# A change to a kernel

A Trainium2 kernel in Tile. Each change is traced through the code before it is run; then its result is given, and at the end why.

## The inputs

From the reference program:

~~~python
D_MODEL = 1024
BATCH = 1
SEQ = 512
DEPTH = 1
N_META = 16
EPS = 1e-6
DA_HEADS = 4
DA_HEAD_DIM = 64
DA_V_DIM = 2 * DA_HEAD_DIM
DA_WIDTH = DA_HEADS * DA_V_DIM
ROPE_THETA = 500000.0
ROPE_DIM = DA_HEAD_DIM // 4
Q_BLOCK = 128
GLA_HEADS = 4
GLA_DK = 64
GLA_DV = 128
GLA_WIDTH = GLA_HEADS * GLA_DV
GLA_GATE_RANK = 16
GLA_TAU = 16.0
GLA_CHUNK = 64
MIX_WIDTH = DA_WIDTH + GLA_WIDTH
IN_SIZES = (DA_HEADS * 2 * DA_HEAD_DIM, DA_HEADS * 2 * DA_HEAD_DIM, DA_WIDTH, GLA_HEADS * GLA_DK, GLA_HEADS * GLA_DK, GLA_WIDTH, GLA_WIDTH, GLA_GATE_RANK, GLA_GATE_RANK)
IN_WIDTH = sum(IN_SIZES)
PEER_HEADS = 8
PEER_NKEYS = 128
PEER_EXPERTS = PEER_NKEYS * PEER_NKEYS
PEER_KEY_DIM = 128
PEER_TOPK = 16
PEER_BLOCK = 256
kernel_name = 'hymba_diffattn_gla_peer_encoder'
_drawn_inputs = setup_inputs
def setup_inputs(seed: int = 0) -> dict:
    key = jax.random.key(seed)
    ks = jax.random.split(key, 24)
    nrm = lambda k, shape, s: jax.random.normal(k, shape, jnp.float32) * s
    gain = lambda k, shape: 1.0 + 0.02 * jax.random.normal(k, shape, jnp.float32)
    return {
        'x': nrm(ks[0], (BATCH, SEQ, D_MODEL), 1.0),
        'meta_tokens': nrm(ks[1], (N_META, D_MODEL), 1.0),
        'ln1_w': gain(ks[2], (DEPTH, D_MODEL)),
        'w_in': nrm(ks[3], (DEPTH, D_MODEL, IN_WIDTH), D_MODEL ** -0.5),
        'da_lambda_q1': nrm(ks[4], (DEPTH, DA_HEAD_DIM), 0.1),
        'da_lambda_k1': nrm(ks[5], (DEPTH, DA_HEAD_DIM), 0.1),
        'da_lambda_q2': nrm(ks[6], (DEPTH, DA_HEAD_DIM), 0.1),
        'da_lambda_k2': nrm(ks[7], (DEPTH, DA_HEAD_DIM), 0.1),
        'da_subln_w': gain(ks[8], (DEPTH, DA_V_DIM)),
        'gla_gate_w2_f': nrm(ks[9], (DEPTH, GLA_GATE_RANK, GLA_HEADS * GLA_DK), GLA_GATE_RANK ** -0.5),
        'gla_gate_b_f': nrm(ks[10], (DEPTH, GLA_HEADS * GLA_DK), 0.1),
        'gla_gate_w2_b': nrm(ks[11], (DEPTH, GLA_GATE_RANK, GLA_HEADS * GLA_DK), GLA_GATE_RANK ** -0.5),
        'gla_gate_b_b': nrm(ks[12], (DEPTH, GLA_HEADS * GLA_DK), 0.1),
        'gla_norm_w': gain(ks[13], (DEPTH, GLA_DV)),
        'w_out': nrm(ks[14], (DEPTH, MIX_WIDTH, D_MODEL), MIX_WIDTH ** -0.5),
        'ln2_w': gain(ks[15], (DEPTH, D_MODEL)),
        'peer_w_q': nrm(ks[16], (DEPTH, D_MODEL, PEER_HEADS * 2 * PEER_KEY_DIM), D_MODEL ** -0.5),
        'peer_sub_keys': nrm(ks[17], (DEPTH, PEER_HEADS, 2, PEER_NKEYS, PEER_KEY_DIM), PEER_KEY_DIM ** -0.5),
        'peer_u': nrm(ks[18], (DEPTH, PEER_EXPERTS, D_MODEL), D_MODEL ** -0.5),
        'peer_v': nrm(ks[19], (DEPTH, PEER_EXPERTS, D_MODEL), PEER_HEADS ** -0.5),
        'final_norm_w': gain(ks[20], (D_MODEL,)),
    }
def setup_inputs(seed=0):
    import zlib
    import numpy as np
    out = dict(_drawn_inputs(seed))
    spreads = {}
    factors = {'da_subln_w': 31.382,
     'gla_gate_b_f': 2.972,
     'gla_gate_b_b': 3.164,
     'gla_norm_w': 44.652,
     'final_norm_w': 25.839,
     'ln2_w': 18.465}
    for name, (base, spread) in spreads.items():
        noise = np.random.default_rng([zlib.crc32(name.encode()), seed]).standard_normal(out[name].shape)
        drawn = base * np.exp(spread * noise) if base else spread * noise
        out[name] = jnp.asarray(drawn.astype(out[name].dtype))
    for name, factor in factors.items():
        out[name] = (out[name] * factor).astype(out[name].dtype)
    return out
~~~

## The kernel

This version passes the check below. Parts that the changes do not touch are left out, as marked.

~~~python
import math
from contextlib import ExitStack
import numpy as np
import concourse.bass as bass
import concourse.tile as tile
from concourse import mybir
F32 = mybir.dt.float32
F32R = mybir.dt.float32r
F16 = mybir.dt.float16
BF = mybir.dt.bfloat16
I32 = mybir.dt.int32
I16 = mybir.dt.int16
U32 = mybir.dt.uint32
AF = mybir.ActivationFunctionType
ALU = mybir.AluOpType
AX = mybir.AxisListType
SYNC = mybir.DependencyInfo(mybir.DependencyClass.Sync, mybir.DependencyReason.DATA)
PSUM = bass.MemoryType.PSUM
DRAM = bass.MemoryType.DRAM
P = 128
D = 1024
KD = D // P
T = 512
NT = T // P
NM = 16
TM = T + NM
EPS = 1e-6
H = 4
LAM0 = 0.2
PH = 8
NK = 128
TOPK = 16
NE = NK * NK
LEVELS = [64, 32, 16, 8, 4, 2, 1]
ND = T - P
GS = 2.0 ** 14
SB = 3
AHEAD = 2
LAG = 4
GP = 0
GA = 5
NSTG = 2
ET = 3
VR = 5
VG = 6
RA = 0.9
RV = 0.5
RUV = 2.8
LA = 72
NCAND = 80
G1 = 8
ATAG = "aagp"
BL = 32
OB = 8
def _emit(ctx, tc, I, out, dbg=None, stop=None):
    nc = tc.nc
    dbg = dbg or {}
    def dump(name, src):
        if name in dbg:
            nc.sync.dma_start(out=dbg[name], in_=src)
    cst = ctx.enter_context(tc.tile_pool(name="cst", bufs=1))
    stm = ctx.enter_context(tc.tile_pool(name="stm", bufs=3))
    big = ctx.enter_context(tc.tile_pool(name="big", bufs=1))
    drm = ctx.enter_context(tc.tile_pool(name="drm", bufs=1, space=DRAM))
    psum = {}
    def bank(shape=(P, 512), tag="a"):
        pool, bufs = psum[tag]
        return pool.tile(list(shape), F32, name="bank" + tag, tag="bank" + tag, bufs=bufs)
    def load_c(name, shape, dt=F32):
        t_ = cst.tile(list(shape), dt, name=name)
        nc.sync.dma_start(out=t_, in_=I[name])
        return t_
    def load_b(name, n):
        t_ = cst.tile([P, n], F32, name=name)
        nc.sync.dma_start(out=t_, in_=I[name].to_broadcast([P, n]))
        return t_
    def stream(src, bufs=SB, eng=None):
        raw = stm.tile([P, 1024], F32, name="raw", tag="raw", bufs=3)
        nc.sync.dma_start(out=raw, in_=src)
        hi = stm.tile([P, 1024], F32R, name="hi", tag="hi", bufs=bufs)
        nc.scalar.copy(hi, raw)
        lo = stm.tile([P, 1024], F32R, name="lo", tag="lo", bufs=bufs)
        (eng or nc.vector).tensor_sub(lo, raw, hi.bitcast(F32))
        return hi, lo
    plan, ready = [], []
    def nxt():
        while plan and len(ready) < AHEAD + 1:
            ready.append(stream(*plan.pop(0)))
        return ready.pop(0)
    def mm3(o, ah, al, bh, bl, start, stop):
        nc.tensor.matmul(o, lhsT=ah, rhs=bh, start=start, stop=False)
        nc.tensor.matmul(o, lhsT=ah, rhs=bl, start=False, stop=False)
        return nc.tensor.matmul(o, lhsT=al, rhs=bh, start=False, stop=stop)
    def split(hi, lo, src):
        nc.scalar.copy(hi, src)
        nc.vector.tensor_sub(lo, src, hi.bitcast(F32))
    def rstd(dst, ss, n):
        nc.scalar.activation(dst, ss, AF.Ln, scale=1.0 / n, bias=eps[:dst.shape[0]])
        nc.scalar.activation(dst, dst, AF.Exp, scale=-0.5)
        nc.vector.tensor_scalar(ss, ss, 1.0 / n, EPS, op0=ALU.mult, op1=ALU.add)
        nc.vector.tensor_mul(ss, ss, dst)
        nc.vector.tensor_mul(ss, ss, dst)
        nc.vector.tensor_scalar(ss, ss, -0.5, 1.5, op0=ALU.mult, op1=ALU.add)
        nc.vector.tensor_mul(dst, dst, ss)
    nc.scalar.preload_act_table_set("natural_log_exp_and_others")
    ident = load_c("ident", [P, P])
    eps = cst.tile([P, 1], F32, name="eps")
    nc.vector.memset(eps, EPS)
    hn0 = cst.tile([P, D], F32, name="hn0")
    acc0 = cst.tile([P, D], F32, name="acc0")
    idx = cst.tile([P, NK], I32, name="idx")
    sact = cst.tile([P, NK], F32, name="sact")
    gate0 = cst.tile([P, PH, TOPK], F32, name="gate0")
    ln2 = cst.tile([P, KD], F32, name="ln2")
    nc.sync.dma_start(out=ln2, in_=I["ln2"])
    io16 = cst.tile([P, TOPK], F32, name="io16")
    nc.sync.dma_start(out=io16, in_=I["iota"][:, :TOPK].to_broadcast([P, TOPK]))
    act_hi = big.tile([P, KD, TM], F32R, name="act_hi", tag="act_hi")
    act_lo = big.tile([P, KD, TM], F32R, name="act_lo", tag="act_lo")
    hT_d = drm.tile([P, KD, ND], F32, name="hT_d")
    W_d = drm.tile([P, ND // BL, NK, BL], F32, name="W_d")
    A_d = drm.tile([P, NK, ND], F32, name="A_d")
    front = ExitStack()
    psf = front.enter_context(tc.tile_pool(name="psf", bufs=1, space=PSUM))
    psum.update(a=(psf, 4), g=(psf, 2), p=(psf, 2))
    f1 = front.enter_context(tc.tile_pool(name="f1", bufs=1))
    f2 = front.enter_context(tc.tile_pool(name="f2", bufs=2))
    def te(name, shape, dt=F32):
        return f2.tile(list(shape), dt, name=name, tag="te", bufs=3)
    def tg(name, shape, dt=F32):
        return f2.tile(list(shape), dt, name=name, tag="tg", bufs=7)
    def tq(name, shape, dt=F32):
        return f2.tile(list(shape), dt, name=name, tag="tq", bufs=4)
    def fx(name, shape, tag, dt=F32):
        return f1.tile(list(shape), dt, name=name, tag=tag)
    def top16(a, ai, sc):
        nc.vector.max(a[:, 0:8], sc)
        nc.vector.max_index(ai[:, 0:8], a[:, 0:8], sc)
        nc.vector.match_replace(sc, a[:, 0:8], sc, -3.0e38)
        nc.vector.max(a[:, 8:16], sc)
        nc.vector.max_index(ai[:, 8:16], a[:, 8:16], sc)
    def topk2(tsv_, tiv_, sm, cand, tf, eq, zs):
        ts_ = tsv_.rearrange("p (h c) r -> p h c r", c=2)
        ti_ = tiv_.rearrange("p (h c) r -> p h c r", c=2)
        nc.vector.tensor_copy(tf, ti_)
        nc.vector.tensor_add(cand[:, :, 0:16], ts_[:, :, 1, :], ts_[:, :, 0, 0:1].to_broadcast([P, PH, 16]))
        nc.vector.tensor_add(cand[:, :, 16:72].rearrange("p h (a b) -> p h a b", b=8),
                             ts_[:, :, 1, None, 0:8].to_broadcast([P, PH, 7, 8]),
                             ts_[:, :, 0, 1:8, None].to_broadcast([P, PH, 7, 8]))
        nc.vector.tensor_add(cand[:, :, 72:80], ts_[:, :, 0, 8:16], ts_[:, :, 1, 0:1].to_broadcast([P, PH, 8]))
        bsv = sm("bsv")
        bp = sm("bp", U32)
        for h in range(PH):
            top16(bsv[:, h, :], bp[:, h, :], cand[:, h, :])
        gate = sm("gate")
        nc.vector.tensor_sub(gate, bsv, bsv[:, :, 0:1].to_broadcast([P, PH, TOPK]))
        nc.scalar.activation(gate, gate, AF.Exp)
# ... lines 158 to 176 left out
        for j, pos in enumerate((rf, cf)):
# ... lines 178 to 185 left out
            res.append(o)
        return gate, res[0], res[1]
    anchors = []
    GB = 32
    def gather(src, hk):
        r = gat[0]()
        g = nc.gpsimd.indirect_dma_start(out=r, out_offset=None, in_=src,
                                         in_offset=bass.IndirectOffsetOnAxis(ap=idx[:, hk:hk + 1], axis=0))
        if len(anchors) > 2:
            tc.add_manual_dep(g.ins, anchors[-3], SYNC, reason="pace")
        return r
    pend = []
    lag = [LAG]
    def use():
        half, hk, r = pend.pop(0)
        if half:
            nc.vector.scalar_tensor_tensor(acc0, r, sact[:, hk:hk + 1], acc0, op0=ALU.mult, op1=ALU.add)
            return
        nc.vector.tensor_tensor_reduce(r, r, hn0, scale=1.0, scalar=0.0, op0=ALU.mult, op1=ALU.add,
                                       accum_out=sact[:, hk:hk + 1])
        if hk % GB == GB - 1:
            w = slice(hk + 1 - GB, hk + 1)
            nc.scalar.activation(sact[:, w], sact[:, w], AF.Gelu)
            nc.vector.tensor_mul(sact[:, w], sact[:, w], gate0.rearrange("p h r -> p (h r)")[:, w])
    def flush():
        while pend:
            use()
    def sparse():
        for half in range(2):
            for hk in range(NK):
                if len(pend) > lag[0]:
                    use()
                pend.append((half, hk, gather(I["uv"[half]], hk)))
                yield
        flush()
# ... lines 221 to 225 left out
    for t in range(1, NT + 1):
        r = P if t < NT else NM
        nc.sync.dma_start(out=xt_[t][:r], in_=I["x"][t * P:(t + 1) * P, :] if t < NT else I["meta"])
    for t in range(NT + 1):
        r = P if t < NT else NM
        xt = xt_[t]
        ss = f2.tile([P, 1], F32, name="ss")
        xn = te("xn", [P, D])
        nc.scalar.activation(xn[:r], xt[:r], AF.Square, accum_out=ss[:r])
        rs = f2.tile([P, 1], F32, name="rs")
        rstd(rs[:r], ss[:r], D)
        nc.vector.scalar_tensor_tensor(xn[:r], xt[:r], rs[:r], ln1[:r], op0=ALU.mult, op1=ALU.mult)
        for hf in range(2):
            b = bank((P, 4, P))
            for k in range(4):
                kk = hf * 4 + k
# ... lines 242 to 248 left out
    rot = f1.tile([P, P], F32, name="rot")
# ... lines 250 to 255 left out
    def gemm_t(m, meta):
        hi, lo = nxt()
        hi = hi.rearrange("p (k m) -> p k m", m=P)
        lo = lo.rearrange("p (k m) -> p k m", m=P)
        b = bank(tag="g")
        bm = bank(tag="g") if meta else None
        for k in range(KD):
            mm3(b[:m], hi[:, k, :m], lo[:, k, :m], act_hi[:, k, :T], act_lo[:, k, :T], k == 0, k == KD - 1)
            if meta:
                mm3(bm[:m, :NM], hi[:, k, :m], lo[:, k, :m], act_hi[:, k, T:], act_lo[:, k, T:], k == 0, k == KD - 1)
        return b, bm
    def proj_rope(c, meta, name):
        n = TM if meta else T
        b, bm = gemm_t(P, meta)
        raw = tq("rraw", [P, TM])
        nc.scalar.copy(raw[:, :T], b)
        if meta:
            nc.scalar.copy(raw[:, T:], bm[:, :NM])
        br = bank(tag="p")
        nc.tensor.matmul(br, lhsT=rot, rhs=raw[:, :T], start=True, stop=True)
        if meta:
            brm = bank(tag="p")
            nc.tensor.matmul(brm[:, :NM], lhsT=rot, rhs=raw[:, T:], start=True, stop=True)
        dst = f1.tile([P, n], F32, name=name)
        nc.vector.tensor_mul(dst[:, :T], br, rops[:, :T])
        if meta:
            nc.vector.tensor_mul(dst[:, T:], brm[:, :NM], rops[:, T:])
        nc.gpsimd.tensor_mul(raw[:, :n], raw[:, :n], ropc[:, :n])
        nc.vector.tensor_add(dst, dst, raw[:, :n])
        return dst
    def proj_half(c0, n, evac):
        parts = [nxt() for c in range(2)]
        for t in range(n):
            r = P if t < NT else NM
            cols = slice(t * P, t * P + r)
            b = bank(tag="g")
            for k in range(KD):
                hi, lo = parts[k // 4]
                w = slice((k % 4) * 256, (k % 4) * 256 + 256)
                mm3(b[:r, :256], act_hi[:, k, cols], act_lo[:, k, cols], hi[:, w], lo[:, w], k == 0, k == KD - 1)
            evac(t, r, b[:r, :256])
    lam4 = fx("lam4", [P, 4, 64], "S0")
    nc.sync.dma_start(out=lam4.rearrange("p a b -> p (a b)"), in_=I["lam"].to_broadcast([P, 256]))
    lsum = f1.tile([P, 2], F32, name="lsum")
    ljunk = fx("ljunk", [P, 64], "S1")
    for j in range(2):
        nc.vector.tensor_tensor_reduce(ljunk, lam4[:, 2 * j, :], lam4[:, 2 * j + 1, :], scale=1.0, scalar=0.0,
                                       op0=ALU.mult, op1=ALU.add, accum_out=lsum[:, j:j + 1])
    nc.scalar.activation(lsum, lsum, AF.Exp)
    nlam = f1.tile([P, 1], F32, name="nlam")
    nc.vector.tensor_sub(nlam, lsum[:, 1:2], lsum[:, 0:1])
    nc.vector.tensor_scalar(nlam, nlam, -LAM0, None, op0=ALU.add)
    subw = f1.tile([P, P], F32, name="subw")
    nc.sync.dma_start(out=subw, in_=I["subln"].to_broadcast([P, P]))
    nc.vector.tensor_scalar(subw, subw, 1.0 - LAM0, None, op0=ALU.mult)
    glan = f1.tile([P, P], F32, name="glan")
    nc.sync.dma_start(out=glan, in_=I["glan"].to_broadcast([P, P]))
    mixa = fx("mixa", [P, 4, T], "mixa")
    mixb = fx("mixb", [P, 4, T], "mixb")
    def attn_meta():
        smeta = tg("smeta", [P, 2, NT, H, NM])
        for c in range(2):
            rows = slice(64 * c, 64 * c + 64)
            b = bank((P, NT, H, NM))
            for qt in range(NT):
                for h in range(H):
                    nc.tensor.matmul(b[:, qt, h, :], lhsT=qT[h][rows, qt * P:(qt + 1) * P], rhs=kT[h][rows, T:],
                                     start=True, stop=True)
            nc.scalar.copy(smeta[:, c], b)
        return smeta
    def attn_unit(qt, h, da, tag="a"):
        qc = slice(qt * P, (qt + 1) * P)
        s = [bank(tag=tag), bank(tag=tag)]
        sm = smeta[:, :, qt, h, :]
        for c in range(2):
            rows = slice(64 * c, 64 * c + 64)
            nc.tensor.matmul(s[c], lhsT=qT[h][rows, qc], rhs=kT[h][rows, :T], start=True, stop=True)
        mx = f2.tile([P, 4], F32, name="mx")
        for c in range(2):
            nc.vector.tensor_reduce(mx[:, c:c + 1], s[c], axis=AX.X, op=ALU.max)
        nc.vector.tensor_reduce(mx[:, 2:4], sm, axis=AX.X, op=ALU.max)
        nb = f2.tile([P, 2], F32, name="nb")
        nc.vector.tensor_max(nb, mx[:, 0:2], mx[:, 2:4])
        nc.vector.tensor_scalar(nb, nb, -0.125, None, op0=ALU.mult)
        pr = te("pr", [P, 2, TM])
        z = f2.tile([P, 4], F32, name="zz")
        for c in range(2):
            nc.scalar.activation(pr[:, c, :T], s[c], AF.Exp, bias=nb[:, c:c + 1], scale=0.125,
                                 accum_out=z[:, c:c + 1])
            nc.scalar.activation(pr[:, c, T:], sm[:, c, :], AF.Exp, bias=nb[:, c:c + 1], scale=0.125,
                                 accum_out=z[:, 2 + c:3 + c])
        zt = f2.tile([P, 2], F32, name="zt")
        nc.vector.tensor_add(zt, z[:, 0:2], z[:, 2:4])
        rz = f2.tile([P, 2], F32, name="rz")
        nc.vector.reciprocal(rz, zt)
        sf = f2.tile([P, 1], F32, name="sf")
        nc.vector.scalar_tensor_tensor(sf, zt[:, 0:1], nlam, rz[:, 1:2], op0=ALU.mult, op1=ALU.mult)
        nc.vector.scalar_tensor_tensor(pr[:, 0, :], pr[:, 1, :], sf, pr[:, 0, :], op0=ALU.mult, op1=ALU.add)
        bt = s[0].rearrange("p (t n) -> p t n", n=P)
        btm = s[1][:, :P]
        bo = s[1][:, P:2 * P]
        for t in range(NT):
            nc.tensor.transpose(out=bt[:, t, :], in_=pr[:, 0, t * P:(t + 1) * P], identity=ident)
        nc.tensor.transpose(out=btm[:NM, :P], in_=pr[:, 0, T:], identity=ident)
        aT = tg("aT", [P, 5, P])
        nc.scalar.copy(aT[:, :4, :], bt)
        nc.vector.tensor_copy(aT[:NM, 4, :], btm[:NM, :P])
        for t in range(NT + 1):
            r = P if t < NT else NM
            nc.tensor.matmul(bo, lhsT=aT[:r, t, :], rhs=vN[t][:r, h * P:(h + 1) * P], start=(t == 0), stop=(t == NT))
        nc.scalar.activation(da[:, h, :], bo, AF.Copy, scale=rz[:, 0:1])
    def attn_fin(qt, da):
        ss = f2.tile([P, H], F32, name="ss4")
        y = tg("dy", [P, H, P])
        for h in range(H):
            nc.vector.tensor_tensor_reduce(y[:, h, :], da[:, h, :], da[:, h, :], scale=1.0, scalar=0.0,
                                           op0=ALU.mult, op1=ALU.add, accum_out=ss[:, h:h + 1])
        rs = f2.tile([P, H], F32, name="rs4")
        rstd(rs, ss, P)
        for h in range(H):
            nc.vector.scalar_tensor_tensor(y[:, h, :], da[:, h, :], rs[:, h:h + 1], subw, op0=ALU.mult, op1=ALU.mult)
        dump(f"da{qt}", y)
        b = bank((P, H, P))
        for h in range(H):
            nc.tensor.transpose(out=b[:, h, :], in_=y[:, h, :], identity=ident)
        nc.scalar.copy(mixa[:, :, qt * P:(qt + 1) * P], b)
    w2 = tg("w2", [32, 512])
    nc.sync.dma_start(out=w2, in_=I["w2"])
    gb = f1.tile([P, 4], F32, name="gb")
    nc.sync.dma_start(out=gb, in_=I["gb"])
    msk = f1.tile([P, len(LEVELS), P], I16, name="msk")
    nc.sync.dma_start(out=msk, in_=I["msk"])
    ones = f1.tile([P, P + 1], F32, name="ones")
    nc.vector.memset(ones, 1.0)
    zT = tg("zT", [32, TM])
    b, bm = gemm_t(32, True)
    nc.scalar.copy(zT[:, :T], b[:32])
    nc.scalar.copy(zT[:, T:], bm[:32, :NM])
    def proj_g(c, meta, scale, name):
        b, bm = gemm_t(P, meta)
        o = f1.tile([P, TM if meta else T], F32, name=name)
        nc.scalar.activation(o[:, :T], b, AF.Copy, scale=scale)
        if meta:
            nc.scalar.activation(o[:, T:], bm[:, :NM], AF.Copy, scale=scale)
        return o
    gk = [proj_g(8 + c, True, 1.0, f"gk{c}") for c in range(2)]
    gq = [proj_g(10 + c, False, 0.125, f"gq{c}") for c in range(2)]
    def proj_gv(pair):
        gv = fx(f"gv{pair}", [P, NT + 1, 256], "gvs")
        def ev(t, r, b):
            nc.scalar.copy(gv[:r, t, :], b)
        proj_half(4 + 2 * pair, NT + 1, ev)
        return gv
    def proj_gr(pair):
        gr = fx(f"gr{pair}", [P, NT, 256], "grs")
        def ev(t, r, b):
            e = tq("sil", [P, 2, 256])
            nc.scalar.activation(e[:, 0], b, AF.Exp, scale=-1.0)
            nc.vector.tensor_scalar(e[:, 0], e[:, 0], 1.0, None, op0=ALU.add)
            nc.vector.reciprocal(e[:, 0], e[:, 0])
            nc.vector.tensor_mul(e[:, 1], e[:, 0], b)
            nc.gpsimd.tensor_mul(gr[:, t, :].rearrange("p (h v) -> p h v", h=2),
                                 e[:, 1].rearrange("p (h v) -> p h v", h=2), glan[:, None, :].to_broadcast([P, 2, P]))
        proj_half(8 + 2 * pair, NT, ev)
        return gr
    def log_gate(dr, pair, n0, n1, garr):
        n = n1 - n0
        b = bank()
        nc.tensor.matmul(b[:, :n], lhsT=w2[:, dr * 256 + pair * P:dr * 256 + pair * P + P], rhs=zT[:, n0:n1],
                         start=True, stop=True)
        bias = gb[:, dr * 2 + pair:dr * 2 + pair + 1]
        a = tg("lga", [P, T])
        nc.scalar.activation(a[:, :n], b[:, :n], AF.Abs, bias=bias)
        nc.scalar.activation(a[:, :n], a[:, :n], AF.Exp, scale=-1.0)
        nc.scalar.activation(a[:, :n], a[:, :n], AF.Ln, bias=1.0)
        m = tg("lgm", [P, T])
        nc.vector.tensor_scalar(m[:, :n], b[:, :n], bias, 0.0, op0=ALU.add, op1=ALU.min)
        c = max(1, n // P)
# ... lines 434 to 437 left out
    def gla_pair(pair):
        gv = proj_gv(pair) if pair == 0 else None
        pre = []
        for dr in range(2):
            g = tg("garr", [P, 4, P + 1])
            log_gate(dr, pair, 0, T, g)
            pf = f1.tile([P, 4, P + 1], F32, name=f"pre{dr}")
# ... lines 445 to 448 left out
        gm = f2.tile([P, 1, NM + 1], F32, name="gm")
        log_gate(0, pair, T, TM, gm)
        Fm = f2.tile([P, NM + 1], F32, name="Fm")
        nc.vector.tensor_tensor_scan(Fm, ones[:, :NM + 1], gm[:, 0, :], 0.0, op0=ALU.mult, op1=ALU.add)
        dump(f"Fi{pair}", Fi)
        dump(f"Bi{pair}", Bi)
        AT = [fx(f"AT{hh}", [P, 4, P], f"AT{hh}") for hh in range(2)]
        def pairmm(q_, k_, hh):
            rows = slice(64 * hh, 64 * hh + 64)
            b = bank((P, 4, P))
            for c in range(4):
                cs = slice(c * P, (c + 1) * P)
                nc.tensor.matmul(b[:, c, :], lhsT=k_[rows, cs], rhs=q_[rows, cs], start=True, stop=True)
            return b
        for hh in range(2):
            b = pairmm(gq[pair], gk[pair], hh)
            nc.scalar.activation(AT[hh], b, AF.Copy, scale=2.0)
        for li, s in enumerate(LEVELS):
            ef = te("ef", [P, 2, T])
            nb = P // (2 * s)
            E = ef[:, 0, :].rearrange("p (c b w s) -> p c b w s", c=4, b=nb, w=2)
            Fv = ef[:, 1, :].rearrange("p (c b w s) -> p c b w s", c=4, b=nb, w=2)
            vf = Fi[:, :, 1:].rearrange("p c (b w s) -> p c b w s", b=nb, w=2)
            vb = Bi[:, :, :P].rearrange("p c (b w s) -> p c b w s", b=nb, w=2)
            sh = [P, 4, nb, s]
            fm = vf[:, :, :, 0, s - 1:s].to_broadcast(sh)
            bm_ = vb[:, :, :, 1, 0:1].to_broadcast(sh)
# ... lines 476 to 486 left out
        for hh in range(2):
            dump(f"AT{pair}{hh}", AT[hh])
        gv = proj_gv(pair) if pair else gv
        gr = proj_gr(pair)
        yield
        qx, st = [], []
        for dr in range(2):
            A = pre[dr]
            ef = te("ef", [P, 2, T])
            E = ef[:, 0, :].rearrange("p (c w) -> p c w", c=4)
            Fv = ef[:, 1, :].rearrange("p (c w) -> p c w", c=4)
            tot = A[:, :, P:].to_broadcast([P, 4, P])
            if dr == 0:
                nc.scalar.activation(E, A[:, :, 1:], AF.Exp, scale=1.0 / 16.0)
                nc.vector.tensor_sub(Fv, tot, A[:, :, 1:])
                nc.scalar.activation(Fv, Fv, AF.Exp, scale=1.0 / 16.0)
            else:
                nc.scalar.activation(Fv, A[:, :, :P], AF.Exp, scale=1.0 / 16.0)
                nc.vector.tensor_sub(E, tot, A[:, :, :P])
                nc.scalar.activation(E, E, AF.Exp, scale=1.0 / 16.0)
            dt = f2.tile([P, 4], F32, name="dtot")
            nc.scalar.activation(dt, A[:, :, P], AF.Exp, scale=1.0 / 16.0)
            q_ = tg("qx", [P, T])
            nc.vector.tensor_mul(q_, ef[:, 0, :], gq[pair])
            nc.vector.tensor_mul(ef[:, 1, :], ef[:, 1, :], gk[pair][:, :T])
            qx.append(q_)
            b = bank((P, 4, P))
            for c in range(4):
                nc.tensor.transpose(out=b[:, c, :], in_=ef[:, 1, c * P:(c + 1) * P], identity=ident)
            kn = tg("kn", [P, 4, P])
            nc.scalar.copy(kn, b)
            S = fx(f"S{dr}", [P, 4, P], f"S{dr}")
            if dr == 0:
                em = f2.tile([P, NM], F32, name="em")
                nc.vector.tensor_sub(em, Fm[:, NM:].to_broadcast([P, NM]), Fm[:, 1:])
                nc.scalar.activation(em, em, AF.Exp, scale=1.0 / 16.0)
                nc.vector.tensor_mul(em, em, gk[pair][:, T:])
                bm2 = bank()
                nc.tensor.transpose(out=bm2[:NM, :P], in_=em, identity=ident)
                kmn = f2.tile([NM, P], F32, name="kmn")
                nc.scalar.copy(kmn, bm2[:NM, :P])
                b = bank()
                nc.tensor.matmul(b[:, :256], lhsT=kmn, rhs=gv[:NM, NT, :], start=True, stop=True)
                for hh in range(2):
                    r = slice(64 * hh, 64 * hh + 64)
                    nc.vector.tensor_copy(S[r, 0, :], b[r, hh * P:hh * P + P])
                order = [(0, 1), (1, 2), (2, 3)]
            else:
                order = [(3, 2), (2, 1), (1, 0)]
            for n_, (c, c1) in enumerate(order):
                b = bank()
                nc.tensor.matmul(b[:, :256], lhsT=kn[:, c, :], rhs=gv[:, c, :], start=True, stop=True)
                for hh in range(2):
                    r = slice(64 * hh, 64 * hh + 64)
                    if dr == 1 and n_ == 0:
                        nc.vector.tensor_copy(S[r, c1, :], b[r, hh * P:hh * P + P])
                    else:
                        nc.vector.scalar_tensor_tensor(S[r, c1, :], S[r, c, :], dt[r, c:c + 1],
                                                       b[r, hh * P:hh * P + P], op0=ALU.mult, op1=ALU.add)
            st.append(S)
            yield
        for hh in range(2):
            h = pair * 2 + hh
            r = slice(64 * hh, 64 * hh + 64)
            hc = slice(hh * P, hh * P + P)
            b = bank((P, 4, P))
            for c in range(4):
                cs = slice(c * P, c * P + P)
# ... lines 555 to 557 left out
                nc.tensor.matmul(b[:, c, :], lhsT=qx[0][r, cs], rhs=st[0][r, c, :], start=False, stop=True)
            go = tg("go", [P, 4, P])
            nc.scalar.copy(go, b)
            y = tg("gy", [P, 4, P])
            ss = f2.tile([P, 4], F32, name="ss4")
            for c in range(4):
                nc.vector.tensor_tensor_reduce(y[:, c, :], go[:, c, :], go[:, c, :], scale=1.0, scalar=0.0,
                                               op0=ALU.mult, op1=ALU.add, accum_out=ss[:, c:c + 1])
            rs = f2.tile([P, 4], F32, name="rs4")
            rstd(rs, ss, P)
            for c in range(4):
                nc.vector.scalar_tensor_tensor(y[:, c, :], go[:, c, :], rs[:, c:c + 1], gr[:, c, hc],
                                               op0=ALU.mult, op1=ALU.mult)
            dump(f"go{h}", y)
            b = bank((P, 4, P))
            for c in range(4):
                nc.tensor.transpose(out=b[:, c, :], in_=y[:, c, :], identity=ident)
            nc.scalar.copy(mixb[:, h, :], b.rearrange("p c n -> p (c n)"))
            yield
    for _ in gla_pair(0):
        pass
    vN = [f1.tile([P, 512], F32, name=f"vN{t}") for t in range(NT + 1)]
    for hf in range(2):
        def evv(t, r, b):
            nc.scalar.copy(vN[t][:r, hf * 256:hf * 256 + 256], b)
        proj_half(2 * hf, NT + 1, evv)
    kT = [proj_rope(c, True, f"kT{c}") for c in range(4)]
    qT = [proj_rope(4 + c, False, f"qT{c}") for c in range(4)]
    for h in range(H):
        dump(f"kT{h}", kT[h])
        dump(f"qT{h}", qT[h])
    for t in range(NT):
        dump(f"vN{t}", vN[t])
    gla1 = gla_pair(1)
    for _ in range(G1):
        next(gla1)
    smeta = attn_meta()
    da = None
    for u in range(NT * H):
        if u % H == 0:
            da = tg("da", [P, H, P])
        attn_unit(u // H, u % H, da, ATAG[u % len(ATAG)])
        if u % H == H - 1:
            attn_fin(u // H, da)
        next(gla1, None)
    mtag = [f"kT{c}" for c in range(4)] + [f"qT{c}" for c in range(4)]
    mtag += ["vN0", "vN1", "vN2", "vN3", "gk0", "gk1", "gq0", "gq1"]
    mixs = []
    for k in (4, 5, 6, 7, 0, 1, 2, 3):
        mh = fx(f"mixh{k}", [P, T], mtag[2 * k], F32R)
        ml = fx(f"mixl{k}", [P, T], mtag[2 * k + 1], F32R)
        split(mh, ml, (mixa, mixb)[k // 4][:, k % 4, :])
        mixs.append((k, mh, ml))
    hTt = [fx("hTa", [P, 4, T], "mixa"), fx("hTb", [P, 4, T], "mixb")]
    hT = [hTt[c // 4][:, c % 4, :] for c in range(KD)]
    bs = bank()
    def wo_post(c, b):
        hc = hT[c]
        nc.scalar.copy(hc, b)
        nc.sync.dma_start(out=hT_d[:, c, :], in_=hc[:, P:])
        sq = tq("sq", [P, T])
        nc.scalar.activation(sq, b, AF.Square)
        nc.tensor.matmul(bs, lhsT=ones[:, :P], rhs=sq, start=(c == 0), stop=(c == KD - 1))
    prev = None
    for c in range(KD):
        hi, lo = nxt()
        hi = hi.rearrange("p (k m) -> p k m", m=P)
        lo = lo.rearrange("p (k m) -> p k m", m=P)
        xr = tq("xr", [P, NT, P])
        nc.sync.dma_start(out=xr, in_=I["x"][:, c * P:(c + 1) * P].rearrange("(t p) d -> p t d", p=P))
        b = bank(tag="g")
        for j, (k, mh, ml) in enumerate(mixs):
            mm3(b, hi[:, k, :], lo[:, k, :], mh, ml, j == 0, j == KD - 1)
# ... lines 631 to 638 left out
    def nat0(dst):
        for hf in range(2):
            b = bank((P, 4, P), tag="p")
            for k in range(4):
                nc.tensor.transpose(out=b[:, k, :], in_=hT[hf * 4 + k][:, :P], identity=ident)
            nc.scalar.copy(dst[:, hf * 512:hf * 512 + 512], b.rearrange("p k n -> p (k n)"))
    nat0(acc0)
    rsb = tq("rsb", [P, T])
    rss = tq("rss", [P, T])
    nc.scalar.copy(rss, bs)
    rstd(rsb, rss, D)
    hn_hi = big.tile([P, KD, T], F32R, name="hn_hi", tag="act_hi")
    hn_lo = big.tile([P, KD, T], F32R, name="hn_lo", tag="act_lo")
# ... lines 652 to 657 left out
    if stop == "front":
        return
    psd = ctx.enter_context(tc.tile_pool(name="psd", bufs=1, space=PSUM))
    psum.update(a=(psd, 6), g=(psd, 2))
    w1 = ctx.enter_context(tc.tile_pool(name="w1", bufs=1))
    w2p = ctx.enter_context(tc.tile_pool(name="w2p", bufs=2))
    mid = ExitStack()
    wk = mid.enter_context(tc.tile_pool(name="wk", bufs=1))
    wk2 = mid.enter_context(tc.tile_pool(name="wk2", bufs=2))
    keys = wk.tile([P, 2 * PH, NK], F32, name="keys", tag="k8", bufs=2)
    nc.sync.dma_start(out=keys, in_=I["keys"])
    ioh = wk.tile([P, NK], F16, name="ioh")
    iof = wk.tile([P, NK], F32, name="iof")
    nc.sync.dma_start(out=iof, in_=I["iota"].to_broadcast([P, NK]))
    nc.vector.tensor_copy(ioh, iof)
    tsv = wk.tile([P, NT, 2 * PH, TOPK], F32, name="tsv")
    tiv = wk.tile([P, NT, 2 * PH, TOPK], U32, name="tiv")
    for hp in range(2 * PH):
        hi, lo = nxt()
        hi = hi.rearrange("p (k m) -> p k m", m=P)
        lo = lo.rearrange("p (k m) -> p k m", m=P)
        b = bank()
        for k in range(KD):
            mm3(b, hi[:, k, :], lo[:, k, :], hn_hi[:, k, :], hn_lo[:, k, :], k == 0, k == KD - 1)
        pq = wk.tile([P, T], F32, name="pq", tag="p2k", bufs=4)
        nc.scalar.copy(pq, b)
        b = bank((P, NT, NK), tag="g")
        for t in range(NT):
            nc.tensor.matmul(b[:, t, :], lhsT=pq[:, t * P:(t + 1) * P], rhs=keys[:, hp, :], start=True, stop=True)
        sc = wk.tile([P, NT, NK], F32, name="sc", tag="p2k", bufs=4)
        nc.scalar.copy(sc, b)
        for t in range(NT):
            top16(tsv[:, t, hp, :], tiv[:, t, hp, :], sc[:, t, :])
    sp = sparse()
    gat = [None]
    gat[0] = lambda: wk.tile([P, D], F32, name="gat", tag="gat", bufs=GA)
    def topk2w(t):
        def sm(name, dt=F32):
            return wk2.tile([P, PH, TOPK], dt, name="sm_" + name)
        return topk2(tsv[:, t], tiv[:, t], sm, wk2.tile([P, PH, NCAND], F32, name="cand"),
                     wk2.tile([P, PH, 2, TOPK], BF, name="tf"),
                     wk.tile([P, PH, TOPK, TOPK], BF, name="eq", tag="gat", bufs=GA), wk2.tile([P, PH], F32, name="zs"))
    if stop == "topk":
        for t in range(NT):
# ... lines 702 to 704 left out
            dump(f"i2{t}", b)
        return
    def res_tile(vp_, c2):
        hr = vp_.tile([P, 2, ND], F32, name="hr", tag="vraw", bufs=VR)
        nc.sync.dma_start(out=hr, in_=hT_d[:, 2 * c2:2 * c2 + 2, :])
        return hr
    def wbuild():
        g, a, b_ = topk2w(0)
# ... lines 713 to 717 left out
        for t in range(1, NT):
            g, a, b_ = topk2w(t)
            tr = bank((P, 3, P))
            for j, s_ in enumerate((g, a, b_)):
                nc.tensor.transpose(out=tr[:, j, :], in_=s_.rearrange("p h r -> p (h r)"), identity=ident)
            gT = wk2.tile([P, P], F32, name="gT")
            nc.scalar.activation(gT, tr[:, 0, :], AF.Copy, scale=GS)
            iT = wk2.tile([P, 2, P], F16, name="iT")
            nc.scalar.copy(iT, tr[:, 1:3, :])
            gh = wk2.tile([P, P], F16, name="gh")
            nc.vector.tensor_copy(gh, gT)
            gl = wk2.tile([P, P], F32, name="gl")
            nc.vector.tensor_sub(gl, gT, gh)
            yield 16.0
            for n0 in range(0, P, BL):
                stg = wk.tile([P, NK, BL], F32, name="stg", bufs=NSTG)
                for q0 in range(0, BL, OB):
# ... lines 735 to 737 left out
                    o12 = wk.tile([P, 2, OB, NK], F16, name="o12", tag="k8", bufs=2)
                    nc.vector.tensor_tensor(o12, iT[:, :, ms, None].to_broadcast(sh),
                                            ioh[:, None, None, :].to_broadcast(sh), op=ALU.is_equal)
                    ol = wk2.tile([P, OB, NK], F16, name="ol")
                    nc.gpsimd.tensor_mul(ol, o12[:, 0], gl[:, ms, None].to_broadcast([P, OB, NK]))
                    for q1 in range(0, OB, 4):
                        b = bank((P, 4, NK))
                        for q2 in range(4):
                            q_ = q1 + q2
                            nn = slice(m0 + q_, m0 + q_ + 1)
                            oh = wk2.tile([P, NK], F16, name="oh", bufs=6)
# ... lines 749 to 755 left out
    U, V = {}, {}
    def u_split(i):
        if i < NK and i not in U:
            U[i] = stream(I["uT"][i], eng=nc.gpsimd if i < LA and i % 3 == 2 else None)
    def v_split(i):
        if i < NK and i not in V:
            raw = vp.tile([P, 1024], F32, name="vraw", tag="vraw", bufs=VR)
            nc.sync.dma_start(out=raw, in_=I["v"][i * P:(i + 1) * P, :])
            vhl = vp.tile([P, 2, 1024], F32R, name="vhl", bufs=3)
            V[i] = vhl[:, 0, :], vhl[:, 1, :]
            split(V[i][0], V[i][1], raw)
    def u_tile(i, spill):
# ... lines 768 to 770 left out
        ul = ul.rearrange("p (k m) -> p k m", m=P)
        b = bank(tag="g")
        for k in range(KD):
            m = mm3(b[:, :ND], uh[:, k, :], ul[:, k, :], hn_hi[:, k, P:], hn_lo[:, k, P:], k == 0, k == KD - 1)
        if spill:
            anchors.append(m.ins.name)
        act = w1.tile([P, ND], F32, name="act", bufs=3)
        nc.scalar.activation(act, b[:, :ND], AF.Gelu)
        if spill:
            nc.scalar.dma_start(out=A_d[:, i, :], in_=act)
        return act
    WI = 4
    vacc = []
    def v_tile(i, act, wt):
        gs_ = w2p.tile([P, ND], F32, name="gs_", tag="p2k", bufs=4)
        nc.vector.tensor_mul(gs_.rearrange("p (b n) -> p b n", n=BL), act.rearrange("p (b n) -> p b n", n=BL), wt)
        gh_ = w2p.tile([P, ND], F32R, name="gh_")
        gl_ = w2p.tile([P, ND], F32R, name="gl_")
# ... lines 789 to 802 left out
    def pull(n):
        credit[0] += n
        while credit[0] >= 1.0:
            credit[0] -= 1.0
            next(sp, None)
    def v_init():
        flush()
        mid.close()
        vp_ = ctx.enter_context(tc.tile_pool(name="vp", bufs=1))
        gat[0] = lambda: vp_.tile([P, D], F32, name="gat", tag="gat", bufs=VG)
        lag[0] = VG - 1
        vacc.extend([bank() for _ in range(2)] for _ in range(NT - 1))
        for c2 in range(KD // 2):
            hr = res_tile(vp_, c2)
            for cc in range(2):
                c = 2 * c2 + cc
                for t in range(NT - 1):
                    nc.tensor.matmul(vacc[t][c // 4][:, (c % 4) * P:(c % 4 + 1) * P],
                                     lhsT=hr[:, cc, t * P:(t + 1) * P], rhs=ident, start=(c % 4 == 0), stop=False,
                                     skip_group_check=True)
        return vp_
    WA = {}
    def w_load(b):
        if b * WI < NK and b not in WA:
            wa = vp.tile([P, 2, WI, ND], F32, name="wa", bufs=3)
            wt = wa[:, 0].rearrange("p w n -> p (w n)").rearrange("p (b w n) -> p b w n", w=WI, n=BL)
            nc.sync.dma_start(out=wt, in_=W_d[:, :, b * WI:b * WI + WI, :])
            if b * WI < LA:
                nc.sync.dma_start(out=wa[:, 1], in_=A_d[:, b * WI:b * WI + WI, :])
            WA[b] = wt, wa[:, 1]
# ... lines 833 to 837 left out
    for i in range(LA):
# ... lines 839 to 852 left out
        if 6 <= i < LA - ET - GP or i >= LA - ET:
            pull(RA)
    acts = {}
    for i in range(NK):
# ... lines 857 to 863 left out
        wt, sa = WA[i // WI]
        v_tile(i, acts.pop(i) if i >= LA else sa[:, i % WI, :], wt[:, :, i % WI, :])
        v_split(i + 2)
        pull(RV if i < LA else RUV)
    for _ in sp:
        pass
    fnw = vp.tile([P, D], F32, name="fnw", tag="gat", bufs=VG)
    nc.sync.dma_start(out=fnw, in_=I["fnw"].to_broadcast([P, D]))
    def finish(t, src):
        o = vp.tile([P, D], F32, name="fo", tag="gat", bufs=VG)
        ss = w2p.tile([P, 2], F32, name="fss")
        for j, s_ in enumerate(src):
            nc.scalar.activation(o[:, j * 512:j * 512 + 512], s_, AF.Square, accum_out=ss[:, j:j + 1])
        rs = w2p.tile([P, 1], F32, name="frs")
        nc.vector.tensor_add(ss[:, 0:1], ss[:, 0:1], ss[:, 1:2])
        rstd(rs, ss[:, 0:1], D)
        for j, s_ in enumerate(src):
            w = slice(j * 512, j * 512 + 512)
            nc.vector.scalar_tensor_tensor(o[:, w], s_, rs, fnw[:, w], op0=ALU.mult, op1=ALU.mult)
        nc.sync.dma_start(out=out[t * P:(t + 1) * P, :], in_=o)
    finish(0, (acc0[:, :512], acc0[:, 512:]))
    for t in range(1, NT):
        finish(t, vacc[t - 1])
def _lay(inp):
# ... lines 888 to 890 left out
    def tcols(c0, n=P):
        return w[:, c0:c0 + n].reshape(KD, P, n).transpose(1, 0, 2)
    o = {}
    o["x"] = a["x"][0]
# ... lines 895 to 927 left out
    o["v"] = a["peer_v"][0]
    pos = np.concatenate([np.arange(NM, TM), np.arange(NM)]).astype(f)
    inv = np.power(f(500000.0), -np.arange(0, 16, 2, dtype=f) / f(16)).astype(f)
    ang = (pos[:, None] * inv[None, :]).astype(f)
    cs, sn = np.cos(ang).astype(f), np.sin(ang).astype(f)
    rc, rs = np.ones((P, TM), f), np.zeros((P, TM), f)
    rot = np.zeros((P, P), f)
    for c in range(2):
        for j in range(8):
            d0 = 64 * c + j
            rc[d0] = rc[d0 + 8] = cs[:, j]
            rs[d0] = rs[d0 + 8] = sn[:, j]
            rot[d0 + 8, d0] = -1.0
            rot[d0, d0 + 8] = 1.0
    o["ropc"], o["rops"], o["rot"] = rc, rs, rot
    m = np.zeros((P, len(LEVELS), P), np.int16)
    ii = np.arange(P)
    for li, s in enumerate(LEVELS):
        same = (ii[:, None] // (2 * s)) == (ii[None, :] // (2 * s))
# ... lines 947 to 952 left out
def kernel(**inputs):
    import concourse.bacc as bacc
    from concourse.bass_utils import run_bass_kernel_spmd
    arrays = _lay(inputs)
    nc = bacc.Bacc("TRN2", target_bir_lowering=False, num_devices=1)
    I = {k: nc.dram_tensor(k, v.shape, mybir.dt.from_np(v.dtype), kind="ExternalInput").ap() for k, v in arrays.items()}
    out = nc.dram_tensor("out", (T, D), F32, kind="ExternalOutput").ap()
    with tile.TileContext(nc) as tc, ExitStack() as ctx:
        _emit(ctx, tc, I, out)
    r = run_bass_kernel_spmd(nc, [arrays], core_ids=[0])
    return r.results[0]["out"].reshape(1, T, D)
~~~

## The check

Each version is built for the chip and then run in the instruction-level simulator with its race detector on. The run must end, and the outputs must be finite and agree with the reference within bounds. A version can fail by a data race, a semaphore race, a deadlock, NaN or inf, wrong values, a read of memory that it has not written, or a refusal by the build. The simulator fills memory that was never written with NaN and refuses most reads of bytes that still belong to an earlier tile. Tile gives a tile its slot at its first write; tiles of one tag take their slots in the order in which the code first writes them, while other ready work may be reordered; a deadlock over slots is found when the kernel is built.

## Change 1, to the kernel above

~~~diff
--- before.py
+++ after.py
@@ -38,18 +38,20 @@
 AHEAD = 2
 LAG = 4
 GP = 0
+TG = 5
+TQ = 6
 GA = 5
 NSTG = 2
 ET = 3
 VR = 5
 VG = 6
-RA = 0.9
+RA = 1.0
 RV = 0.5
 RUV = 2.8
 LA = 72
 NCAND = 80
 G1 = 8
-ATAG = "aagp"
+ATAG = "gpgpgpgpagapagap"
 BL = 32
 OB = 8
 def _emit(ctx, tc, I, out, dbg=None, stop=None):
@@ -128,9 +130,9 @@
     def te(name, shape, dt=F32):
         return f2.tile(list(shape), dt, name=name, tag="te", bufs=3)
     def tg(name, shape, dt=F32):
-        return f2.tile(list(shape), dt, name=name, tag="tg", bufs=7)
+        return f2.tile(list(shape), dt, name=name, tag="tg", bufs=TG)
     def tq(name, shape, dt=F32):
-        return f2.tile(list(shape), dt, name=name, tag="tq", bufs=4)
+        return f2.tile(list(shape), dt, name=name, tag="tq", bufs=TQ)
     def fx(name, shape, tag, dt=F32):
         return f1.tile(list(shape), dt, name=name, tag=tag)
     def top16(a, ai, sc):
@@ -330,25 +332,25 @@
         for c in range(2):
             rows = slice(64 * c, 64 * c + 64)
             nc.tensor.matmul(s[c], lhsT=qT[h][rows, qc], rhs=kT[h][rows, :T], start=True, stop=True)
-        mx = f2.tile([P, 4], F32, name="mx")
+        mx = f2.tile([P, 4], F32, name="mx", bufs=4)
         for c in range(2):
             nc.vector.tensor_reduce(mx[:, c:c + 1], s[c], axis=AX.X, op=ALU.max)
         nc.vector.tensor_reduce(mx[:, 2:4], sm, axis=AX.X, op=ALU.max)
-        nb = f2.tile([P, 2], F32, name="nb")
+        nb = f2.tile([P, 2], F32, name="nb", bufs=4)
         nc.vector.tensor_max(nb, mx[:, 0:2], mx[:, 2:4])
         nc.vector.tensor_scalar(nb, nb, -0.125, None, op0=ALU.mult)
         pr = te("pr", [P, 2, TM])
-        z = f2.tile([P, 4], F32, name="zz")
+        z = f2.tile([P, 4], F32, name="zz", bufs=4)
         for c in range(2):
             nc.scalar.activation(pr[:, c, :T], s[c], AF.Exp, bias=nb[:, c:c + 1], scale=0.125,
                                  accum_out=z[:, c:c + 1])
             nc.scalar.activation(pr[:, c, T:], sm[:, c, :], AF.Exp, bias=nb[:, c:c + 1], scale=0.125,
                                  accum_out=z[:, 2 + c:3 + c])
-        zt = f2.tile([P, 2], F32, name="zt")
+        zt = f2.tile([P, 2], F32, name="zt", bufs=4)
         nc.vector.tensor_add(zt, z[:, 0:2], z[:, 2:4])
-        rz = f2.tile([P, 2], F32, name="rz")
+        rz = f2.tile([P, 2], F32, name="rz", bufs=4)
         nc.vector.reciprocal(rz, zt)
-        sf = f2.tile([P, 1], F32, name="sf")
+        sf = f2.tile([P, 1], F32, name="sf", bufs=4)
         nc.vector.scalar_tensor_tensor(sf, zt[:, 0:1], nlam, rz[:, 1:2], op0=ALU.mult, op1=ALU.mult)
         nc.vector.scalar_tensor_tensor(pr[:, 0, :], pr[:, 1, :], sf, pr[:, 0, :], op0=ALU.mult, op1=ALU.add)
         bt = s[0].rearrange("p (t n) -> p t n", n=P)
@@ -357,16 +359,17 @@
         for t in range(NT):
             nc.tensor.transpose(out=bt[:, t, :], in_=pr[:, 0, t * P:(t + 1) * P], identity=ident)
         nc.tensor.transpose(out=btm[:NM, :P], in_=pr[:, 0, T:], identity=ident)
-        aT = tg("aT", [P, 5, P])
-        nc.scalar.copy(aT[:, :4, :], bt)
-        nc.vector.tensor_copy(aT[:NM, 4, :], btm[:NM, :P])
+        aT = tq("aT", [P, 4, P])
+        aTm = f2.tile([NM, P], F32, name="aTm", bufs=3)
+        nc.scalar.copy(aT, bt)
+        nc.vector.tensor_copy(aTm, btm[:NM, :P])
         for t in range(NT + 1):
-            r = P if t < NT else NM
-            nc.tensor.matmul(bo, lhsT=aT[:r, t, :], rhs=vN[t][:r, h * P:(h + 1) * P], start=(t == 0), stop=(t == NT))
+            nc.tensor.matmul(bo, lhsT=aT[:, t, :] if t < NT else aTm, rhs=vN[t][:P if t < NT else NM, h * P:(h + 1) * P],
+                             start=(t == 0), stop=(t == NT))
         nc.scalar.activation(da[:, h, :], bo, AF.Copy, scale=rz[:, 0:1])
     def attn_fin(qt, da):
         ss = f2.tile([P, H], F32, name="ss4")
-        y = tg("dy", [P, H, P])
+        y = tq("dy", [P, H, P])
         for h in range(H):
             nc.vector.tensor_tensor_reduce(y[:, h, :], da[:, h, :], da[:, h, :], scale=1.0, scalar=0.0,
                                            op0=ALU.mult, op1=ALU.add, accum_out=ss[:, h:h + 1])
@@ -375,7 +378,7 @@
         for h in range(H):
             nc.vector.scalar_tensor_tensor(y[:, h, :], da[:, h, :], rs[:, h:h + 1], subw, op0=ALU.mult, op1=ALU.mult)
         dump(f"da{qt}", y)
-        b = bank((P, H, P))
+        b = bank((P, H, P), tag="g")
         for h in range(H):
             nc.tensor.transpose(out=b[:, h, :], in_=y[:, h, :], identity=ident)
         nc.scalar.copy(mixa[:, :, qt * P:(qt + 1) * P], b)
@@ -595,7 +598,7 @@
     da = None
     for u in range(NT * H):
         if u % H == 0:
-            da = tg("da", [P, H, P])
+            da = tq("da", [P, H, P])
         attn_unit(u // H, u % H, da, ATAG[u % len(ATAG)])
         if u % H == H - 1:
             attn_fin(u // H, da)
~~~

### Trace

1. Diff in order.
 - Constants: `TG = 5`, `TQ = 6`. `RA` goes from 0.9 to 1.0 (credit per trip of the U loop). `ATAG` becomes a 16-letter string choosing bank tags per attention unit.
 - `tg` goes from 7 slots to 5; `tq` from 4 to 6.
 - `mx`, `nb`, `zz`, `zt`, `rz`, `sf` go from the pool's 2 slots to 4.
 - `aT` becomes a `tq` tile [P,4,P]; its 16-row tail moves to a new `aTm` [16,128], 3 slots. The PV matmul reads both.
 - `dy` moves from `tg` to `tq`.
 - `attn_fin`'s transpose bank moves from tag a to g.
 - `da` moves from `tg` to `tq`.

2. Space. The largest printed `tg` tile was `aT`, 5·128·4 = 2560 bytes, times 7 = 17920. It is now `zT`, 528·4 = 2112, times 5 = 10560. `tq` is sized by `rraw`, 2112 bytes: 4 slots 8448, now 6 slots 12672. The sum falls from 26368 to 23232. `aTm` adds 3·512 = 1536, and six small tags with two more slots at 32 bytes add 384. The net change is a reduction of 1216 bytes, so no refusal for space comes from here.

3. `ATAG`. The string counts 8 + 4 + 4 = 16 letters, one per unit for u = 0..15. Unit 0 takes both g banks, unit 1 both p banks, unit 8 two of the four a banks, unit 15 both p. `psum.update(a=(psf, 4), g=(psf, 2), p=(psf, 2))` gives exactly two for g and p. Does a unit need a third? `bt`, `btm` and `bo` are views of `s[0]` and `s[1]`, so two suffice. The g bank in `attn_fin` after units 3, 7, 11, 15 waits on an earlier g unit's `bo` evacuation into `da`, which asks for nothing later on tag g.

4. `aTm`. `nc.vector.tensor_copy(aTm, btm[:NM, :P])` writes all 16 x 128 values before the matmul at t = 4 reads them; `rhs` is `vN[4][:16, ...]`, so both operands have 16 partitions starting at 0. For t = 0..3 `aT[:, t, :]` is filled by the ScalarE copy of `bt`. Every byte read has a writer.

5. `tq` in the attention loop. First writes go aT0, da0, aT1, aT2, aT3, dy0, aT4, da1. Each aT is finished by its own unit's matmuls; `da` ends in `attn_fin`; `dy` ends at the transposes. At most `da`, an aT or two, and `dy` are needed at once, against 6. This tag makes progress.

6. `tg`, permanent tenants. `w2 = tg("w2", [32, 512])` and `zT = tg("zT", [32, TM])` are written before `gla_pair(0)`. Both are read by `log_gate`, `lhsT=w2[:, dr * 256 + pair * P:...], rhs=zT[:, n0:n1]`, which runs again for pair 1. `gla_pair(1)` is traced after all of `gla_pair(0)`. So two of the five slots stay held throughout pair 0, leaving three.

7. Pair 0, gates. In `log_gate`, `lga` and `lgm` are written and then, at left-out lines, presumably `garr`. Printed live set: w2, zT, lga, lgm, garr = 5. It fits, and `lga` and `lgm` end inside the call. Lines 434 to 437, 445 to 448 and 476 to 486 are left out; further `tg` tiles there cannot be counted.

8. Pair 0, state loop. dr 0 writes `qx` (call it qx0) and `kn` (kn0): w2, zT, qx0, kn0 = 4. dr 1 writes qx1: 5. kn1 then needs kn0's slot; kn0's readers are the three `lhsT=kn[:, c, :]` matmuls of dr 0, which need no new `tg` tile. kn1 gets the slot. Held: w2, zT, qx0, qx1, kn1. No stop here.

9. Pair 0, output loop, hh = 0. `go = tg("go", ...)` is written by `nc.scalar.copy(go, b)`; kn1 is released by dr 1's matmuls, so go0 takes its slot. Held: w2, zT, qx0, qx1, go0 = 5. Next `y = tg("gy", ...)` is first written by `tensor_tensor_reduce(y[:, c, :], go[:, c, :], ...)`. It needs a sixth slot; with 7 it had one.

10. Can any of the five be released first?
 - go0: its last readers are the `scalar_tensor_tensor` instructions that write `y`; all its readers write gy0. It waits on gy0.
 - w2 and zT: last read by pair 1's `log_gate`, which writes a `bank()` of tag a and `lga` of tag `tg`, both later in their tags' order than gy0.
 - qx0: read by `rhs=st[0][r, c, :]` with `lhsT=qx[0][r, cs]` for both hh = 0 and hh = 1, since `r` selects the head's 64 rows. It lives until hh = 1's matmuls.
 - qx1: its reader lies in left-out lines 555 to 557; `qx` and `st` collect both directions and the printed matmul has `start=False`, so a read in each hh is nearly certain.

11. Could the hh = 1 matmuls run ahead, being other ready work? They write `b = bank((P, 4, P))` of tag a. Between it and hh = 0's output bank the code takes another tag-a bank: the one transposed from `y[:, c, :]`. Tiles of one tag are first written in code order, so hh = 1's output bank cannot be written before hh = 0's transpose bank, whose first write reads gy0. Four free banks do not help.

12. The cycle: gy0 waits for a slot; the slot waits for qx0 or qx1 to end; that waits for hh = 1's matmuls; they wait for the tag-a transpose of gy0. The other exits return to gy0 too. Nothing depends on timing. Slot allocation happens at build time, so the cycle would be found there.

13. Pair 1 for comparison: w2 and zT end at its gates, `smeta` takes one slot, so smeta, qx0, qx1, go0, gy0 = 5 fit. The five were evidently counted for this phase, not for pair 0.

14. `RA = 1.0`. Pulls happen at i = 6..68 and 69..71, 66 trips, now 66 gathers instead of about 59. `pend` is still bounded by `lag` 4 with 5 `gat` slots until `v_init`, `anchors[-3]` already exists when used, and `for _ in sp` drains any rest. Only pacing moves.

15. Weighing. The hunks on `ATAG`, `aTm`, `tq` and `RA` close. The `tg` reduction leaves pair 0 one slot short at gy0, on every schedule consistent with tag order. The one unseen link is qx1's reader at lines 555 to 557. The forecast is a deadlock over slots, found by the build.

Verdict before the run: it deadlocks (chance of passing: 6 in 100).

### Result

The version deadlocked.

~~~text
DeadlockException: Deadlock detected!
Tile gy_1083 (needed by I-1085, InstCustomDveAnt from kernel.py::567) is waiting for a slot of tag 'tg' of pool 'f2' (bufs=5); all of that tag's slots are held by go_1081, qx_1005, qx_1046, w2_257, zT_265.
Tile hi_2070 (needed by I-2071, InstTensorCopy from kernel.py::83) is waiting for a slot of tag 'hi' (without tag= or offset=, a tile's tag is its name) of pool 'stm' (bufs=3); all of that tag's slots are held by hi_1786, hi_1825, hi_2064.
Tile raw_3283 (needed by I-3284, InstDMACopy from kernel.py::81) is waiting for a slot of tag 'raw' (without tag= or offset=, a tile's tag is its name) of pool 'stm' (bufs=3); all of that tag's slots are held by raw_2068, raw_2205, raw_2211.
Tile gv1_2061 (needed by I-2099, InstTensorCopy from kernel.py::409) is waiting for a slot of tag 'gvs' of pool 'f1' (bufs=1); all of that tag's slots are held by gv0_520.
Tile bankg_2126 (needed by I-2127, InstMatmult from kernel.py::93) is waiting for a slot of tag 'bankg' (without tag= or offset=, a tile's tag is its name) of pool 'psf' (bufs=2); all of that tag's slots are held by bankg_2074, bankg_2100.
Tile bankp_2604 (needed by I-2606, InstMatmult from kernel.py::334) is waiting for a slot of tag 'bankp' (without tag= or offset=, a tile's tag is its name) of pool 'psf' (bufs=2); all of that tag's slots are held by bankp_2459, bankp_2460.
If the tiles on a line above must be live at the same time, raise bufs= for their tag or give some of them another tag.
  line 963, in kernel: with tile.TileContext(nc) as tc, ExitStack() as ctx:
~~~

## Trying a fix

Steps 9 to 12 found it: `gy_1083` needs a sixth `tg` slot while `go_1081`, `qx_1005`, `qx_1046`, `w2_257` and `zT_265` hold all five. The later waits follow. `gy` needs another home; `tq` provides one without the bytes of a sixth `tg` slot.

~~~diff
--- before.py
+++ after.py
@@ -562,5 +562,5 @@
             go = tg("go", [P, 4, P])
             nc.scalar.copy(go, b)
-            y = tg("gy", [P, 4, P])
+            y = tq("gy", [P, 4, P])
             ss = f2.tile([P, 4], F32, name="ss4")
             for c in range(4):
~~~

At the failing point `tg` now needs exactly w2, zT, both qx and go: five. In pair 1 it needs smeta, both qx and go. `gy` takes 2048 bytes, below the 2112 of a `tq` slot, so the pools do not grow. In code order `gy` ends at its transposes and shares `tq` with at most a live `da`, against six slots. Unseen lines and faults later in the build remain the risk, but a pass is likely. Chance of passing: 88 in 100.

The patched version passed the check.

The pass confirms that `gy` on `tq` removes the slot wait, and that no second fault that the check can find was hidden; the patched version was not run on a chip. It is a cure: five `tg` slots now hold what must be live. `gy` gives up its place on `tg` and shares six `tq` slots with `da`, `aT` and `dy`. `TG = 6` is another place to mend, at 2112 bytes more.

## Why change 1 failed

The rule decides it: when all slots of a tag are held, a tile of that tag gets one only when an earlier tile of the tag has ended, and tiles of one tag are first written in code order. The stated order of first writes gives the second half, the message the first. If the tiles live at one point of the code outnumber the slots, and none can end without the next one, no order helps. Before the change seven slots left `gy` room.

On a chip. The build stops while the instructions are being ordered, so no program exists and nothing reaches a chip.

The trace in hindsight. Steps 9 to 12 decided it, and they hold. The result settles the doubt of steps 10 and 15 about `qx1`, whose reader stands in left-out lines: it still held its slot. Step 7's "presumably `garr`" and the unseen `tg` tiles there caused no earlier stop.

Step 13 counts the output loop of pair 1 with `gy` on `tg`; its "evidently counted for this phase" is a guess. In the patched version that loop needs four `tg` slots, for `smeta`, both `qx` and `go`.

Step 5 holds for the printed order. Whether `proj_gr(1)`, which also puts `sil` on `tq`, runs inside that loop depends on yields in left-out lines; the `sil` tiles end inside that call either way. In the patched version `gy` joins that tag, and the pass bears out that six slots suffice. Step 14's "bounded by `lag` 4" is loose: `if len(pend) > lag[0]` lets `pend` reach 5 entries, which the 5 `gat` slots just hold.

To carry over. When `bufs` of a shared tag is cut, count the tiles of that tag live at once in every phase that uses it, including long-lived tenants such as `w2` and `zT` that wait for a later phase.
